# A change to a kernel

A Trainium2 kernel in Tile. Each change is traced through the code before it is run; then its result is given, and at the end why.

## The inputs

From the reference program:

~~~python
D_MODEL = 1024
BATCH = 1
SEQ = 1024
DEPTH = 1
DEC_BATCH = 8
DEC_SEQ = 4
PAST_LEN = 8192
PAGE_SIZE = 128
MLSTM_WIDTH = D_MODEL // 2
MLSTM_HEADS = 4
MLSTM_DH = MLSTM_WIDTH // MLSTM_HEADS
MLSTM_CHUNK = 64
SGU_WIDTH = D_MODEL // 4
SGU_HEADS = 4
SGU_DH = SGU_WIDTH // SGU_HEADS
SGU_CHUNK = 128
POOL_WIDTH = D_MODEL - MLSTM_WIDTH - SGU_WIDTH
POOL_WINDOWS = (2, 4, 8, 16)
POOL_GROUPS = len(POOL_WINDOWS)
POOL_DG = POOL_WIDTH // POOL_GROUPS
POOL_BUF = max(POOL_WINDOWS) - 1
PEER_HEADS = 8
PEER_NKEYS = 128
PEER_EXPERTS = PEER_NKEYS ** 2
PEER_TOPK = 16
PEER_DQ = 256
PEER_DK = PEER_DQ // 2
PEER_BLOCK = 128
ALPHA = (2 * DEPTH) ** 0.25
BETA = (8 * DEPTH) ** -0.25
LN_EPS = 1e-5
IN_COLS = 4 * MLSTM_WIDTH + 2 * MLSTM_HEADS + 2 * SGU_WIDTH + POOL_WIDTH
IN_SPLITS = [int(s) for s in np.cumsum([MLSTM_WIDTH] * 4 + [2 * MLSTM_HEADS] + [SGU_WIDTH] * 2 + [POOL_WIDTH])[:-1]]
kernel_name = 'hymba_mlstm_sgu_pool_peer_deepnorm_step'
~~~

The reference program's inputs, by name, type and shape:

~~~text
x_prompt: float32 [1, 1024, 1024]
x_sample: float32 [8, 4, 1024]
state_mlstm_C: float32 [1, 8, 4, 128, 128]
state_mlstm_n: float32 [1, 8, 4, 128]
state_mlstm_m: float32 [1, 8, 4]
state_pool: float32 [1, 8, 15, 256]
c_prompt: float32 [1, 1024]
c_sample: float32 [8, 1024]
w_ada: float32 [1, 1024, 6144]
b_ada: float32 [1, 6144]
w_in: float32 [1, 1024, 2824]
b_gate: float32 [1, 8]
mh_g: float32 [1, 512]
sgu_g: float32 [1, 256]
sgu_b: float32 [1, 256]
w_s: float32 [1, 4, 128, 128]
b_s: float32 [1, 4, 128]
w_pool: float32 [1, 4, 64, 64]
pool_scale: float32 [1, 256]
w_o: float32 [1, 1024, 1024]
ln1_g: float32 [1, 1024]
ln1_b: float32 [1, 1024]
w_pq: float32 [1, 1024, 2048]
peer_keys: float32 [1, 8, 2, 128, 128]
peer_u: float32 [1, 16384, 1024]
peer_v: float32 [1, 16384, 1024]
ln2_g: float32 [1, 1024]
ln2_b: float32 [1, 1024]
~~~

## The kernel

This version passes the check below. Parts that the changes do not touch are left out, as marked.

~~~python
from contextlib import ExitStack
import concourse.bass as bass
import concourse.tile as tile
from concourse import mybir
from concourse._compat import with_exitstack
F32 = mybir.dt.float32
F16 = mybir.dt.float16
BF16 = mybir.dt.bfloat16
I32 = mybir.dt.int32
U32 = mybir.dt.uint32
U16 = mybir.dt.uint16
AF = mybir.ActivationFunctionType
ALU = mybir.AluOpType
AX = mybir.AxisListType
P = 128
D = 1024
KD = D // P
NT = 8
NS = 32
NB = 8
H = 4
DH = 128
EPS = 1e-5
# ... lines 24 to 40 stand in the diff
PASSES = [0, 1], [2, 3, 4, 5, 6, 7, 8]
FRONT = [0, 1], [2, 3], [4, 5], [6]
BACK = [7, NT],
ND = len(DENSE) * P
# ... lines 45 to 50 stand in the diff
NCAND = sum(n for _, n in CANDS)
def _cand_blocks():
# ... lines 53 to 63 left out
def kernel_body(ctx: ExitStack, tc: tile.TileContext, A, O):
    nc = tc.nc
    mm, tr = nc.tensor.matmul, nc.tensor.transpose
    V, S = nc.vector, nc.scalar
    small = ctx.enter_context(tc.tile_pool(name="small", bufs=1))
    dram = ctx.enter_context(tc.tile_pool(name="dram", bufs=1, space=bass.MemoryType.DRAM))
    psum = ctx.enter_context(tc.tile_pool(name="psum", bufs=1, space=bass.MemoryType.PSUM))
    class Scope:
        def __init__(self, name, side=None):
            self.cm = tc.tile_pool(name=name, bufs=1, side=side)
            self.pool = self.cm.__enter__()
        def close(self):
            self.cm.__exit__(None, None, None)
        def tile(self, name, shape, dtype=F32, bufs=1, tag=None):
            return self.pool.tile(list(shape), dtype, name=name, tag=tag or name, bufs=bufs)
    cur = {"front": Scope("front"), "proj": Scope("proj"), "rows": Scope("rows", "right")}
    def fin(name, n=D):
        if "fin" in cur:
            return cur["fin"].tile(name, (P, n), F32, BUFS[n], f"fin{n}")
        return xslab(name, (P, n)) if n == D else stream(name, (P, n))
    def run(*parts):
        busy = [0.0, 0.0, 0.0]
        parts = [[0.0, i, g, None] for i, g in enumerate(parts)]
        now = 0.0
        late = False
        while parts:
            if "late" in ready and not late:
# ... lines 91 to 97 stand in the diff
            now = p[0]
            ahead = AHEAD.get(p[2].__name__, 0)
            tc.cur_priority -= ahead
            c = next(p[2], "end")
            tc.cur_priority += ahead
            if c == "end":
                parts.remove(p)
            elif c[0] == "wait":
                p[3] = c[1]
            else:
                end = now
                for e in range(3):
                    if c[e]:
                        busy[e] = max(busy[e], now) + c[e]
                        end = max(end, busy[e])
                p[0] += (end - now) * next(w for k, w in reversed(PHASES) if k is None or k in ready).get(p[2].__name__, 1.0)
    def xslab(name, shape=(P, D), dtype=F32):
        return cur["front"].tile(name, shape, dtype, BUFS["x"], "x")
    def slab(name, shape=(P, D), dtype=F32):
        return cur["front"].tile(name, shape, dtype, BUFS["s"], "s")
    def stream(name, shape=(P, D)):
        return cur["front"].tile(name, shape, F32, BUFS["ws"], "ws")
    def half(name, shape=(P, 528), dtype=F32):
        return cur["front"].tile(name, shape, dtype, BUFS["h"], "h")
    W = {}
    def bank(name, shape=(P, 512)):
        return psum.tile(list(shape), F32, name=name, tag="f", bufs=5)
    def keep(name, shape, dtype=F32, bufs=1):
        return small.tile(list(shape), dtype, name=name, tag=name, bufs=bufs)
    def work(name, shape, dtype=F32, bufs=1):
        return cur["front"].tile(name, shape, dtype, bufs)
    def load(name, src, dtype=F32, alloc=None):
        t = (alloc or work)(name, src.shape, dtype)
        nc.sync.dma_start(t, src)
        return t
    ada_d = dram.tile([9, 6 * D], F32, name="ada_d")
# ... lines 134 to 139 stand in the diff
    SH2, G1, SC2, G2 = 2048, 3072, 4096, 5120
    cT = half("cT", (P, KD, 32))
    nc.sync.dma_start(cT, A["cT"])
    ident = load("ident", A["ident"], alloc=keep)
    ce = half("ce", (P, KD, 32))
    S.activation(ce, cT, AF.Exp, scale=-1.0)
    V.tensor_scalar(ce, ce, 1.0, None, op0=ALU.add)
# ... lines 147 to 150 left out
    held = {}
    def g_ada(bi):
        cols = [c0 + e for c0 in ((0, 1024), (3072, 2048), (4096, 5120))[bi] for e in (0, 512)]
        ps = bank("ps_ada")
        ab = held[bi] = stream("adab", (P, 512))
# ... lines 156 to 202 left out
                u = cur["proj"].tile("w", (P, kk, w), F32, BUFS["w"])
# ... lines 204 to 206 left out
            u = cur["proj"].tile("w", (P, 2, kk, w), F16, BUFS["w"])
# ... lines 208 to 219 left out
        ps = ((0, 0),) if len(w) == 1 else ((0, 0), (0, 1), (1, 0))
# ... lines 221 to 226 left out
    C = {}
    def load_consts():
        W["g"] = load("w_g", A["w_g"])
        for nm in ("bgT", "cmask", "cmask_s", "id4", "mhgT", "mneg_s", "keep_s", "bmask_s"):
# ... lines 231 to 236 left out
    def load_mix_consts():
        mt = cur["proj"].tile
        C["band"] = load("band", A["band0"], alloc=mt)
        for nm in ("bandp", "band_s", "bandb_s", "psT", "wpool", "wsT", "wsT_s"):
            C[nm] = load(nm, A[nm], alloc=mt)
        for nm in ("sgu_g", "sgu_b"):
            C[nm] = mt(nm, [P, 256])
            nc.sync.dma_start(C[nm], A[nm].to_broadcast([P, 256]))
        for nm, n in (("wsT", P), ("wsT_s", NS)):
            nc.gpsimd.affine_select(out=C[nm], in_=C[nm], pattern=[[0, 4], [1, n]], compare_op=ALU.is_ge, fill=0.0,
                                    base=0, channel_multiplier=-1)
        for nm, n in (("bs", P), ("bs_s", NS)):
            b = C[nm] = mt(nm, [P, 2, n])
            for e in range(2):
                for c in range(2):
                    nc.sync.dma_start(b[64 * e:64 * e + 64, c, :], A[nm][2 * c + e:2 * c + e + 1, :].to_broadcast([64, n]))
# ... lines 253 to 257 left out
    ready = set()
    X_ = {}
    def modulated(t):
        n = NS if t == NT else P
        X = xslab("X", (P, KD, n))
        if t < NT:
            nc.sync.dma_start(X, A["xT"][t])
            for k in range(KD):
                S.activation(X[:, k, :], X[:, k, :], AF.Identity, scale=adaT[:, k % 4, 2 + k // 4, 0:1],
                             bias=adaT[:, k % 4, k // 4, 0:1])
        else:
            nc.sync.dma_start(X, A["xT_s"])
            for k in range(KD):
                x3 = X[:, k, :].rearrange("p (b i) -> p b i", b=NB)
                for a, op in ((1, ALU.mult), (0, ALU.add)):
                    V.tensor_tensor(out=x3, in0=x3,
                                    in1=adaT[:, k % 4, 2 * a + k // 4, 1:9].unsqueeze(2).to_broadcast([P, NB, 4]), op=op)
        pg = bank("pg", (P, 8))
        for k in range(KD):
# ... lines 277 to 284 stand in the diff
    def rstd_of(mv, n, g, eps=EPS):
        v = mv[:n, :, 1]
# ... lines 287 to 289 left out
        V.tensor_scalar(ve, v, eps, None, op0=ALU.add)
        V.tensor_scalar(y.bitcast(I32), ve.bitcast(I32), 1, None, op0=ALU.arith_shift_right)
        V.tensor_scalar(y.bitcast(I32), y.bitcast(I32), -1.0, float(0x5F3759DF), op0=ALU.mult, op1=ALU.add)
        for i in range(3):
            V.tensor_mul(y2, y, y)
            V.tensor_mul(y2, y2, ve)
            V.tensor_scalar(y2, y2, -0.5, 1.5, op0=ALU.mult, op1=ALU.add)
            V.tensor_mul(v if i == 2 else y, y, y2)
    def heads(a):
# ... lines 299 to 305 stand in the diff
        if j < 2:
            for h in range(H):
                product(bh[:, h, :n], t, w, slice(h * P, h * P + P))
            S.activation(dh[:, :, :n], bh[:, :, :n], AF.Copy, scale=f * DH ** -0.5 if j == 0 else f)
        else:
            product(b[:n], t, w)
# ... lines 312 to 318 stand in the diff
                d3 = d[:n, 0:512]
                S.activation(d3, b[:n], AF.Exp, scale=-f)
                S.activation(d3, d3, AF.Ln, bias=1.0)
                S.activation(d3, d3, AF.Exp, scale=-1.0)
        if t == 0:
            held[j, "qkvo"] = d
        elif j < 2:
# ... lines 326 to 345 stand in the diff
            for j, d in enumerate((qT, kT)):
                nc.sync.dma_start(heads(d[:, 0:512])[:, :, :n], heads(qkvo_d[t, :, j, :])[:, :, :n])
            V.memset(VT[:n, :, 128:129], 1.0)
            nc.sync.dma_start(VT[:n, :, 0:128], heads(qkvo_d[t, :n, 2, :]))
        qT, kT = (heads(d[:, 0:512]) for d in (qT, kT))
# ... lines 351 to 355 left out
        R = work("rows", [4, 6, P], bufs=1)
# ... lines 357 to 361 left out
        S.activation(t0, t0, AF.Exp, scale=-1.0)
        S.activation(t0, t0, AF.Ln, bias=1.0)
        V.scalar_tensor_tensor(out=lf, in0=lf, scalar=0.0, in1=t0, op0=ALU.min, op1=ALU.subtract)
        yield 1.8, 0.3, 0.5 * MB
        kb = C["keep_s"] if smp else C["ones"]
        V.tensor_tensor_scan(out=rb, data0=kb[:, :n], data1=lf, initial=0.0, op0=ALU.mult, op1=ALU.add)
# ... lines 368 to 387 left out
        V.tensor_tensor(out=seg(RT[:, 2, :n]), in0=mpb, in1=seg(rm), op=ALU.subtract)
        S.activation(RT[:, 2, :n], RT[:, 2, :n], AF.Exp)
        V.tensor_tensor(out=seg(RT[:, 1, :n]), in0=seg(RT[:, 0, :n]), in1=mend.to_broadcast([4, nb, L]), op=ALU.subtract)
        S.activation(RT[:, 1, :n], RT[:, 1, :n], AF.Exp)
        dec = work("dec", [4, nb] if smp else [4, 1], bufs=1) if not smp else work("dec_s", [4, nb])
        V.tensor_tensor(out=dec.unsqueeze(2), in0=mp.unsqueeze(2), in1=mend, op=ALU.subtract)
        S.activation(dec, dec, AF.Exp)
        mn = work("m_s" if smp else "m", [4, nb], bufs=2)
        V.tensor_tensor(out=mn.unsqueeze(2), in0=seg(rb)[:, :, L - 1:L], in1=mend, op=ALU.add)
        m_prev[t + 1] = mn
        dg = work("dg_s" if smp else "dg", [4, 4, nb], bufs=1)
        V.tensor_tensor(out=dg, in0=dec.unsqueeze(1).to_broadcast([4, 4, nb]),
                        in1=C["id4"].unsqueeze(2).to_broadcast([4, 4, nb]), op=ALU.mult)
# ... lines 401 to 409 left out
        TT = work("TT", [P, 4, 4], bufs=2)
# ... lines 411 to 426 left out
        pK = bank("pK", (P, H, P))
# ... lines 428 to 435 stand in the diff
            pi = bank("pi", (P, 2, 129))
            for j in range(2):
                mm(pi[:n, j, :], lhsT=WP[:n, 2 * hh + j, :n], rhs=VT[:n, 2 * hh + j, 0:129], start=True, stop=True)
# ... lines 439 to 442 left out
        else:
# ... lines 444 to 457 left out
            for hh in range(2):
# ... lines 459 to 462 left out
                for j in range(2):
                    h = 2 * hh + j
                    V.scalar_tensor_tensor(out=Cst[:, h, 0:129], in0=Cst[:, h, 0:129], scalar=dc[:, h:h + 1],
                                           in1=pc[:, j, :], op0=ALU.mult, op1=ALU.add)
# ... lines 467 to 483 stand in the diff
        for h in range(H):
# ... lines 485 to 501 stand in the diff
        if t == 0:
# ... lines 503 to 505 left out
        return half("YA", (P, 4, P)) if h == 0 else heads(cur["proj"].tile("out", (P, 512), F32, 2))
    def y_done(t, h, Y):
        n = NS if t == NT else P
        if t > 0:
            nc.sync.dma_start(ycat_d[t, :, 4 * h:4 * h + 4, :n], Y[:, :, :n])
        ready.add(("y", t, h))
# ... lines 512 to 524 stand in the diff
        mv = keep("mv", [P, 4, 2], bufs=2)
        for g in range(4):
            V.bn_stats(st[:n, g, :], pv4[:, g, :])
        for g in range(4):
# ... lines 529 to 536 stand in the diff
        if smp:
# ... lines 538 to 570 left out
        Y = y_tile(t, 1)
        pb = bank("pb", (P, 2, P))
        ws = C["wsT_s"] if smp else C["wsT"]
# ... lines 574 to 579 left out
        py = bank("py", (P, 2, P))
# ... lines 581 to 584 left out
        V.tensor_tensor(out=Y[:, 2:4, :n], in0=py[:, :, :n], in1=C["psT"].unsqueeze(2).to_broadcast([P, 2, n]), op=ALU.mult)
# ... lines 586 to 592 left out
        mm(pd, lhsT=C["ones"], rhs=dg.rearrange("p h b -> p (h b)"), start=True, stop=True)
# ... lines 594 to 619 left out
        V.tensor_tensor(out=nq.rearrange("p h (b i) -> p h b i", b=NB),
                        in0=qT[:, :, :n].rearrange("p h (b i) -> p h b i", b=NB),
                        in1=nT.unsqueeze(3).to_broadcast([P, H, NB, 4]), op=ALU.mult)
# ... lines 623 to 638 left out
    def bc_row(name, col, t, alloc=slab, n=D):
        s = alloc(name)
        if t < NT:
            nc.sync.dma_start(s[:, 0:n], ada_d[0:1, col:col + n].to_broadcast([P, n]))
        else:
            for i in range(4):
                nc.sync.dma_start(s[i:NS:4, 0:n], ada_d[1:9, col:col + n])
        return s
# ... lines 647 to 652 left out
    rank = keep("rank16", [P, 3, 16, 16], F16)
    for e in range(3):
# ... lines 655 to 668 stand in the diff
        for t in ts:
            for h in range(2):
                yield from wait(("y", t, h))
# ... lines 672 to 674 left out
        for e in range(2):
            for t in ts:
                py[t, e] = bank("py")
            for k in range(0, KD, 2):
                w = stream("wo", (P, 2, 512))
                nc.sync.dma_start(w, A["w_o"][k * P:(k + 2) * P, e * 512:e * 512 + 512].rearrange("(k p) c -> p k c", p=P))
                for t in ts:
                    for j in range(2):
                        mm(py[t, e][:ns[t]], lhsT=Y_[t][:, k + j, :ns[t]], rhs=w[:, j, :], start=(k + j == 0),
                           stop=(k + j == KD - 1))
                yield 1.72 * len(ts), 0, 0.5 * MB
# ... lines 686 to 692 stand in the diff
            n = ns[t]
            x = slab("x")
# ... lines 695 to 699 left out
            if t < NT:
                x2T = X2[t] = slab("x2T", (P, KD, P))
                for e in range(2):
                    pt = bank("pt", (P, 4, P))
                    for j in range(4):
                        k = 4 * e + j
                        tr(pt[:, j, :], z[t][:, k * P:(k + 1) * P], ident)
                        S.activation(x2T[:, k, :], pt[:, j, :], AF.Identity, scale=GB[:, 0, k:k + 1], bias=GB[:, 1, k:k + 1])
# ... lines 708 to 719 stand in the diff
                    pt = bank("pt", (P, 4, P))
# ... lines 721 to 725 left out
    def g_route(ts, early=False):
# ... lines 727 to 770 left out
    def g_choice(ts, early=False):
# ... lines 772 to 802 left out
        V.tensor_tensor(out=DI[:, :, 1:16], in0=TF[:, :, 1:16], in1=TF[:, :, 0:15], op=ALU.subtract)
# ... lines 804 to 817 left out
        V.tensor_tensor(out=G, in0=PV, in1=PV[:, :, 0:1].to_broadcast([n, nh, 16]), op=ALU.subtract)
# ... lines 819 to 827 left out
        V.tensor_tensor(out=GE, in0=over(PF[:, 0]), in1=steps(0), op=ALU.is_ge)
        V.tensor_tensor(out=OF, in0=GE, in1=steps(1), op=ALU.mult)
        V.tensor_tensor(out=PR[:, 0:8:2], in0=PR[:, 0:8:2], in1=GE, op=ALU.mult)
        total(OF)
        yield 0, 2.8, 0
        V.tensor_tensor(out=PF[:, 1], in0=PF[:, 0], in1=OF[:, :, 0, :], op=ALU.subtract)
        V.tensor_tensor(out=GE, in0=over(PF[:, 1]), in1=steps(2), op=ALU.is_ge)
        V.tensor_tensor(out=PR[:, 1:8:2], in0=PR[:, 1:8:2], in1=GE, op=ALU.mult)
        total(PR)
        V.scalar_tensor_tensor(out=IF, in0=PR[:, 0:8:2, 0, :], scalar=float(P), in1=PR[:, 1:8:2, 0, :], op0=ALU.mult,
                               op1=ALU.add)
# ... lines 839 to 841 left out
    scale = keep("scale", [P, 4])
# ... lines 843 to 845 left out
        S.activation(t, t, AF.Abs, scale=32.0)
        S.activation(u, u, AF.Abs)
        V.tensor_add(t, t, u)
        V.tensor_reduce(out=scale[:, 0:1], in_=t, axis=AX.X, op=ALU.max)
        e = scale[:, 0:1].bitcast(I32)
        V.tensor_scalar(e, e, 0x7F800000, None, op0=ALU.bitwise_and)
# ... lines 852 to 858 left out
    def g_x_split(i, t):
        x2T = X2[t]
        d = slab("xs", (P, 2, KD, P), F16)
# ... lines 862 to 867 stand in the diff
        if "rep" not in C:
            C["rep"] = sc.tile("rep", [P, P, BB], F16)
            V.tensor_copy(C["rep"], iota16.unsqueeze(2).to_broadcast([P, P, BB]))
        IF, G = (top[t][2][:, e].rearrange("p h j -> p (h j)") for e in range(2))
        pt = bank("ptg", (P, 2, P))
# ... lines 873 to 879 left out
        fl = sc.tile("fl", [P, P], F32, 2)
        V.tensor_copy(fx[:, 0:2, :], ix)
        V.tensor_scalar(fx[:, 2, :], pt[:, 1, :], SG_, None, op0=ALU.mult)
        V.scalar_tensor_tensor(out=fx[:, 3, :], in0=pt[:, 1, :], scalar=SG_, in1=fx[:, 2, :], op0=ALU.mult,
                               op1=ALU.subtract)
        V.tensor_copy(fl, fx[:, 3, :])
        yield 0.4, 1.0, 0
# ... lines 887 to 901 stand in the diff
                    for e in range(2):
                        mm(pg[:, j, :], lhsT=ab[:, 0, :, t4 + j], rhs=ab[:, 1 + e, :, t4 + j], start=(e == 0), stop=(e == 1))
                t0 = b * BB % TB + t4
                for e in range(2):
                    S.activation(gs[e][:, :, t0:t0 + 4].rearrange("p c t -> p t c"), pg[:, :, 64 * e:64 * e + 64], AF.Copy)
                yield 0.6, 1.1, 0.4 * MB
# ... lines 908 to 931 stand in the diff
                V.scalar_tensor_tensor(out=us[:, 1], in0=u, scalar=SU, in1=us[:, 0], op0=ALU.mult, op1=ALU.subtract)
        pv3 = A["peer_v"].rearrange("(a b) d -> a b d", b=P)
# ... lines 934 to 939 left out
        def sp_v(x):
            if x in VR:
                v = VR.pop(x)
# ... lines 943 to 959 stand in the diff
                                   op1=ALU.mult)
# ... lines 961 to 983 left out
                E[i] = cur["fin"].tile(f"e{i}", (P, D))
# ... lines 985 to 989 left out
        def end(i):
# ... lines 991 to 999 stand in the diff
        ng = nch // GROUP
# ... lines 1001 to 1014 left out
        nv = 0
        last = None
        for j, op in enumerate(ops):
            if last:
                (coef if last[0] == "s" else acc)(*last[1:])
                if last[:3] == ("o", ng - 1, 1):
# ... lines 1021 to 1031 stand in the diff
                sp_v(nv)
                ld_v(nv + 2)
                nv += 1
# ... lines 1035 to 1041 stand in the diff
    fold = load("fold", A["fold"], alloc=keep)
    it32 = half("iota128", (P, P))
# ... lines 1044 to 1052 left out
        s = cur["rows"].tile("row", (P, D), F32, NROW)
# ... lines 1054 to 1056 left out
    def u_items(t):
# ... lines 1058 to 1060 left out
        x2 = cur["rows"].tile("x2u", [P, D])
# ... lines 1062 to 1071 left out
        def step(k):
            if not smp and k % 16 == 0:
# ... lines 1074 to 1080 stand in the diff
            yield lambda k=k: step(k)
        def finish():
# ... lines 1083 to 1100 left out
    def v_items(t):
        smp = t == NT
        cT_, iT = coef[t]
        pv = [psum.tile([P, 512], F32, name=f"acc{e}", tag=f"acc{e}", bufs=1) for e in range(2)]
        nj = 8 if smp else 32
        hold = {}
        for j in range(nj):
            for q in range(4):
                def step(j=j, q=q):
# ... lines 1110 to 1121 left out
                    def use():
                        for e in range(2):
                            mm(pv[e][32 * q:32 * q + 32, :], lhsT=l, rhs=s[:, e * 512:e * 512 + 512], start=(j == 0),
                               stop=(j == nj - 1), skip_group_check=True)
                    return use
                yield step
        def finish():
# ... lines 1129 to 1141 stand in the diff
                    mm(b[:NS], lhsT=fold, rhs=fs[e], start=True, stop=True)
                    src.append(b)
# ... lines 1144 to 1149 left out
    R = {}
    def load_rows():
        for nm in ("g2", "ln1_g", "ln1_b", "ln2_g", "ln2_b"):
            R[nm] = cur["fin"].tile("r_" + nm, (P, D))
            nc.sync.dma_start(R[nm], (ada_d[0:1, G2:G2 + D] if nm == "g2" else A[nm]).to_broadcast([P, D]))
    def alpha_x1(x, n):
        V.scalar_tensor_tensor(out=x[:n], in0=x[:n], scalar=ALPHA, in1=R["ln1_g"][:n], op0=ALU.mult, op1=ALU.mult)
        V.scalar_tensor_tensor(out=x[:n], in0=R["ln1_b"][:n], scalar=ALPHA, in1=x[:n], op0=ALU.mult, op1=ALU.add)
    ahead = {}
    def g_ahead(t):
# ... lines 1160 to 1162 left out
        ahead[t] = x, bc_row("g2s", G2, t, lambda nm: cur["fin"].tile(nm, (P, D))) if t == NT else R["g2"]
        yield
        yield
        alpha_x1(x, n)
# ... lines 1167 to 1193 stand in the diff
            V.scalar_tensor_tensor(out=x1[:n], in0=x1[:n], scalar=ALPHA, in1=r[:n], op0=ALU.mult, op1=ALU.mult)
            V.tensor_add(z[:n, c], z[:n, c], x1[:n])
# ... lines 1196 to 1198 left out
        for e in range(2):
            c = slice(e * 512, e * 512 + 512)
            r = par_row("ln2_g", c)
            V.tensor_mul(z[:n, c], z[:n, c], r[:n])
            r = par_row("ln2_b", c)
# ... lines 1204 to 1212 stand in the diff
        cur["build"] = Scope("build")
        ready.add("build")
# ... lines 1215 to 1220 stand in the diff
        cur["build"].close()
        cur["front"].close()
        cur["dense"] = Scope("dense")
        cur["fin"] = Scope("fin")
        cur["front"] = Scope("late")
        ready.add("late")
        BUFS["ws"] = 2
        BUFS["s"] = 5
        BUFS["t"] = 2
        dense = g_dense(cur["dense"])
        while "last" not in ready:
            yield next(dense)
        flush(0)
        cur["front"].close()
# ... lines 1235 to 1245 stand in the diff
            for t in ts:
                if j == 0:
# ... lines 1248 to 1255 left out
    def g_even():
        for t in range(0, NT + 1, 2):
            yield from g_rec(t)
    def g_odd():
        for t in range(1, NT, 2):
            yield from g_rec(t)
    def g_gates():
        yield from wait("build")
        for i, t in enumerate(DENSE):
            yield from wait(("routed", t))
# ... lines 1266 to 1272 stand in the diff
    def g_mixed():
        yield from wait(("ada", 2))
        before = None
        for ts in FRONT:
            if before:
                yield from wait(("routing", before[0]))
            yield from g_mix(ts)
            ready.add(("mixed", ts[0]))
            before = ts
        yield from wait("late")
        for ts in BACK:
            yield from g_mix(ts)
            ready.add(("mixed", ts[0]))
            yield from wait(("routed", ts[-1]))
    def g_routed():
        for ts in FRONT + BACK:
            yield from wait(("mixed", ts[0]))
            ready.add(("routing", ts[0]))
            yield from g_route(ts, early=(ts[0] == 0))
    def g_chosen():
        for ts in list(FRONT) + list(BACK):
            yield from wait(("scored", ts[0]))
            yield from g_choice(ts, early=(ts[0] == 0))
            if ts == FRONT[-1]:
# ... lines 1297 to 1308 stand in the diff
        nu = nv = iu = iv = 0
        soon = iter(())
        done = []
        while todo or us or vs or done:
            if us is None and todo and (todo[0], 0) in ready and len(done) < 2:
                t = todo.pop(0)
                us, iu = list(u_items(t)), 0
                nu = len(us) - 1
            if vs is None and done:
                vs, iv = list(v_items(done[0])), 0
                nv = len(vs) - 1
# ... lines 1320 to 1341 stand in the diff
                if R and iv >= nv - 24 and iv % 4 == 0:
# ... lines 1343 to 1349 stand in the diff
                yield from wait(need or (todo[0], 0))
# ... lines 1351 to 1358 stand in the diff
_OUTS = {
# ... lines 1360 to 1430 left out
def kernel(**inputs):
# ... lines 1432 to 1434 left out
    nc = bacc.Bacc("TRN2", target_bir_lowering=False, num_devices=1)
# ... lines 1436 to 1442 stand in the diff
    Cp = o["C_p"]
# ... lines 1444 to 1452 left out
~~~

## The check

Each version is built for the chip and then run in the instruction-level simulator with its race detector on. The run must end, and the outputs must be finite and agree with the reference within bounds. A version can fail by a data race, a semaphore race, a deadlock, NaN or inf, wrong values, a read of memory that it has not written, or a refusal by the build. The simulator fills memory that was never written with NaN and refuses most reads of bytes that still belong to an earlier tile. Tile gives a tile its slot at its first write; tiles of one tag take their slots in the order in which the code first writes them, while other ready work may be reordered; a deadlock over slots is found when the kernel is built. The race detector takes semaphore waits and drains, with what follows from them, as order. Queue order serves between TensorE's matmuls and transposes, except in the row-tile case below; on another engine it does not order a compute instruction's write after an earlier compute instruction's read, whatever the distance. It also counts as data races, when nothing orders them, two engines on one PSUM bank and 32-partition quadrant, reads included; two matmuls from different row tiles of one tiling mode into one bank and quadrant; and two Pool instructions in which different Q7 cores both read or both write the same 16 partitions, the cores being counted from each operand's start partition. A wait on an engine's compute instruction covers its earlier compute instructions. Most reads of SBUF or PSUM bytes last written under another tensor's name are refused, padding included.

## Change 1, to the kernel above

~~~diff
--- before.py
+++ after.py
@@ -24,17 +24,23 @@
 ALPHA = 2.0 ** 0.25
 FAR = 1.0e4
 LOW = -3.0e38
-BUFS = {"ws": 3, "x": 2, "s": 6, "h": 8, "w": 3, "t": 4, D: 1, D // 2: 2}
+BUFS = {"ws": 5, "x": 2, "s": 6, "h": 8, "w": 3, "t": 4, D: 1, D // 2: 2}
 LAG = 4
-AHEAD = {}
-AHEAD_U, AHEAD_V, AHEAD_F = 0, 0, 4000
+AHEAD = {"g_mixed": 1000, "g_routed": 1000, "g_even": 1000, "g_odd": 1000}
+SPLIT = 1
+COND = "ada", 0
+EARLY = "proj", "gate"
+LATE = 0
+HOLD = {}
+AHEAD_S, AHEAD_U, AHEAD_V, AHEAD_F = 2000, 2000, 2000, 4000
+NORM, NORM4, KWA, MHA = 0, 0, 0, 0
 PHASES = (
     (None, {"g_main": 1.0, "g_even": 0.7, "g_odd": 0.7, "g_mixed": 0.5, "g_routed": 0.5, "g_gather": 0.7}),
     (("routed", 0), {"g_main": 1.0, "g_even": 0.6, "g_odd": 0.6, "g_mixed": 0.6, "g_routed": 0.6, "g_gather": 0.5}),
     ("build", {"g_gates": 0.7, "g_even": 0.5, "g_odd": 0.5, "g_mixed": 0.5, "g_routed": 0.5, "g_gather": 0.7}),
     ("late", {"g_gather": 0.8}),
 )
-NROW = 7
+NROW = 5
 MB = 2.78
 GATHERED = (0, 1, 6, 7, NT)
 DENSE = (2, 3, 4, 5)
@@ -45,6 +51,7 @@
 TB = 32
 BB = 16
 NL = 6
+PRE = [4 * g + 3 for g in range(32)]
 GROUP = 4
 SW, SU, SV, SG_, SC = 2.0 ** 8, 2.0 ** 8, 2.0 ** 6, 2.0 ** 12, 0.25
 CANDS = [(j, 16 // (j + 1)) for j in range(16)]
@@ -91,7 +98,7 @@
                 late = True
                 now = max(busy)
                 for x in parts:
-                    x[0] = now
+                    x[0] = now if x[2].__name__ == "g_gather" else now + LATE
             p = min(x for x in parts if x[3] is None or x[3] in ready)
             if p[3] is not None:
                 p[0], p[3] = max(p[0], now), None
@@ -134,6 +141,7 @@
     ycat_d = dram.tile([NT + 1, P, KD, P], F32, name="ycat_d")
     G_d = dram.tile([ND // TB, P, P, TB], F32, name="G_d")
     qkvo_d = dram.tile([NT + 1, P, 4, 512], F32, name="qkvo_d")
+    sd_d = dram.tile([max(len(PRE), 1), P, ND], F32, name="sd_d")
     xd_d = dram.tile([len(DENSE), P, 2, KD, P], F16, name="xd_d")
     x1_d = dram.tile([NT + 1, P, D], F32, name="x1_d")
     x2_d = dram.tile([NT + 1, P, D], F32, name="x2_d")
@@ -277,8 +285,8 @@
             mm(pg[:n, :], lhsT=X[:, k, :n], rhs=W["g"][:, k, :], start=(k == 0), stop=(k == KD - 1))
         S.activation(gates[:n, t, :], pg[:n, :], AF.Copy)
         X_[t] = [X]
-        if t not in PASSES[0]:
-            d = cur["proj"].tile(f"X{t}", (P, 2, KD, n), F16)
+        if SPLIT or t not in PASSES[0]:
+            d = cur["proj"].tile(f"X{t if t > 1 else 6 + t}", (P, 2, KD, n), F16)
             X_[t] = [d[:, 0], d[:, 1]]
             S.activation(d[:, 0], X, AF.Copy)
             V.tensor_sub(d[:, 1], X, d[:, 0])
@@ -299,7 +307,7 @@
         return a.rearrange("p (h c) -> p h c", h=H)
     def g_proj(t, j, w):
         n = NS if t == NT else P
-        f = 1.0 if t in PASSES[0] else 1.0 / SW
+        f = 1.0 / SW if SPLIT or t not in PASSES[0] else 1.0
         d = half("QKVO"[j]) if t == 0 else cur["proj"].tile("out", (P, 512), F32, 2)
         b = bank("pj")
         dh, bh = heads(d[:, 0:512]), heads(b)
@@ -312,7 +320,7 @@
             if j == 2 and t == 0:
                 d4 = heads(d)
                 V.memset(d4[:, :, 128:129], 1.0)
-                S.activation(d4[:, :, 0:128], bh, AF.Copy)
+                S.activation(d4[:, :, 0:128], bh, AF.Copy, scale=f)
             elif j == 2:
                 S.activation(d[:n], b[:n], AF.Copy, scale=f)
             else:
@@ -326,20 +334,20 @@
             nc.sync.dma_start(heads(qkvo_d[t, :, j, :])[:, :, :n], dh[:, :, :n])
         else:
             nc.sync.dma_start(qkvo_d[t, :n, j, :], d[:n])
-        if j == 3:
-            ready.add(("proj", t))
-        yield 6.9 if t in PASSES[0] else 5.2, 0, 0.25 * MB
+        if j >= 2:
+            ready.add((("proj", "gate")[j - 2], t))
+        yield 5.2 if SPLIT or t not in PASSES[0] else 6.9, 0, 0.25 * MB
     gates = work("gates", [P, NT + 1, 8])
     def g_rec(t):
         if t > 0:
             yield from wait(("state", t - 1))
-        yield from wait(("proj", t))
+        yield from wait((EARLY[t > 1], t))
         smp = t == NT
         n = NS if smp else P
         nb = NB if smp else 1
         L = n // nb
         if t == 0:
-            qT, kT, VT, SG = (held.pop((j, "qkvo")) for j in range(4))
+            qT, kT, VT = (held.pop((j, "qkvo")) for j in range(3))
             VT = heads(VT)
         else:
             qT, kT, VT = half("Q"), half("K"), half("VT", (P, H, 132))
@@ -428,8 +436,12 @@
         for h in range(H):
             tr(pK[:n, h, :], kT[:, h, :n], ident)
         KW = half("KW", (P, 512))
-        V.tensor_tensor(out=KW[:n, :].rearrange("p (h d) -> p h d", h=H), in0=pK[:n],
-                        in1=TT[:n, 1, :].unsqueeze(2).to_broadcast([n, H, P]), op=ALU.mult)
+        if KWA:
+            for h in range(H):
+                S.activation(KW[:n, h * P:h * P + P], pK[:n, h], AF.Copy, scale=TT[:n, 1, h:h + 1])
+        else:
+            V.tensor_tensor(out=KW[:n, :].rearrange("p (h d) -> p h d", h=H), in0=pK[:n],
+                            in1=TT[:n, 1, :].unsqueeze(2).to_broadcast([n, H, P]), op=ALU.mult)
         yield 0.9, 0.6, 0
         HN = half("HN", (P, H, 132))
         for hh in range(2):
@@ -467,17 +479,18 @@
             if t == NT - 1:
                 nc.sync.dma_start(O["C_p"], Cst[:, :, 0:129])
             yield 0.9, 0.9, 0
+        ready.add(("state", t))
+        yield from wait(("gate", t))
         if t > 0:
             SG = half("SG")
             nc.sync.dma_start(SG[:n, 0:512], qkvo_d[t, :n, 3, :])
+        else:
+            SG = held.pop((3, "qkvo"))
         SG = SG[:n, 0:512]
-        ready.add(("state", t))
         dn = work("dn", [P, 4], bufs=1)
         V.scalar_tensor_tensor(out=dn[:n], in0=HN[:n, :, 128], scalar=-1.0, in1=TT[:n, 3, :], op0=ALU.mult, op1=ALU.max)
         V.tensor_tensor(out=dn[:n], in0=dn[:n], in1=HN[:n, :, 128], op=ALU.max)
         V.reciprocal(dn[:n], dn[:n])
-        V.tensor_tensor(out=HN[:n, :, 0:128], in0=HN[:n, :, 0:128], in1=dn[:n].unsqueeze(2).to_broadcast([n, H, 128]),
-                        op=ALU.mult)
         yield 0, 1.2, 0
         st = keep("st", [P, 4, 6], bufs=2)
         mv = keep("mv", [P, 4, 2], bufs=2)
@@ -485,17 +498,22 @@
             V.bn_stats(st[:n, h, :], HN[:n, h, 0:128])
         for h in range(H):
             V.bn_aggr(mv[:n, h, :], st[:n, h, :])
+        for _ in range(2):
+            V.tensor_mul(mv[:n, :, 1], mv[:n, :, 1], dn[:n])
         rstd_of(mv, n, 4)
-        for h in range(H):
-            V.tensor_scalar(HN[:n, h, 0:128], HN[:n, h, 0:128], mv[:n, h, 0:1], mv[:n, h, 1:2], op0=ALU.subtract,
-                            op1=ALU.mult)
+        V.tensor_mul(mv[:n, :, 1], mv[:n, :, 1], dn[:n])
+        normalize4(HN[:n, :, 0:128], HN[:n, :, 0:128], mv[:n])
         V.tensor_tensor(out=HN[:n, :, 0:128], in0=HN[:n, :, 0:128], in1=SG.rearrange("p (h d) -> p h d", h=H), op=ALU.mult)
         yield 0, 3.8, 0
         Y = y_tile(t, 0)
         pa = bank("pa", (P, H, P))
         for h in range(H):
             tr(pa[:, h, :n], HN[:n, h, 0:128], ident[:n, :n])
-        V.tensor_tensor(out=Y[:, :, :n], in0=pa[:, :, :n], in1=C["mhgT"].unsqueeze(2).to_broadcast([P, 4, n]), op=ALU.mult)
+        if MHA:
+            for h in range(H):
+                S.activation(Y[:, h, :n], pa[:, h, :n], AF.Copy, scale=C["mhgT"][:, h:h + 1])
+        else:
+            V.tensor_tensor(out=Y[:, :, :n], in0=pa[:, :, :n], in1=C["mhgT"].unsqueeze(2).to_broadcast([P, 4, n]), op=ALU.mult)
         y_done(t, 0, Y)
         yield 0.5, 0.6, 0
     def y_tile(t, h):
@@ -512,13 +530,13 @@
     def g_mixers(t, wvp, wu):
         smp = t == NT
         n = NS if smp else P
-        f = 1.0 if t in PASSES[0] else 1.0 / SW
+        f = 1.0 / SW if SPLIT or t not in PASSES[0] else 1.0
         mt = cur["proj"].tile
         pvp = bank("pvp")
         product(pvp[:n, :], t, wvp)
         pin[t] = work("pin", [P, 256], F32, 2)
         S.activation(pin[t][:n], pvp[:n, 256:512], AF.Copy, scale=f)
-        yield 6.9 if t in PASSES[0] else 5.2, 0, 0
+        yield 5.2 if SPLIT or t not in PASSES[0] else 6.9, 0, 0
         VN = mt("VN", [P, 4, 64])
         pv4 = pvp[:n, 0:256].rearrange("p (g d) -> p g d", g=4)
         st = keep("st", [P, 4, 6], bufs=2)
@@ -529,8 +547,7 @@
             V.bn_aggr(mv[:n, g, :], st[:n, g, :])
         rstd_of(mv, n, 4, EPS / f ** 2)
         vn = VN[:n]
-        for g in range(4):
-            V.tensor_scalar(vn[:, g, :], pv4[:, g, :], mv[:n, g, 0:1], mv[:n, g, 1:2], op0=ALU.subtract, op1=ALU.mult)
+        normalize4(vn, pv4, mv[:n])
         vf = vn.rearrange("p g d -> p (g d)")
         V.tensor_mul(vf, vf, C["sgu_g"][:n])
         V.tensor_add(vf, vf, C["sgu_b"][:n])
@@ -655,14 +672,32 @@
         nc.sync.dma_start(rk[:, e % 2], A["rank"][e:e + 1, :].to_broadcast([P, 256]))
         V.tensor_copy(rank[:, e].rearrange("p r j -> p (r j)"), rk[:, e % 2])
     X2 = {}
-    def ln_rows(z, n):
+    def normalize(out, x, mv):
+        if NORM and "fin2" not in ready:
+            V.scalar_tensor_tensor(out=mv[:, 0:1], in0=mv[:, 0:1], scalar=-1.0, in1=mv[:, 1:2], op0=ALU.mult, op1=ALU.mult)
+            S.activation(out, x, AF.Identity, scale=mv[:, 1:2], bias=mv[:, 0:1])
+        else:
+            V.tensor_scalar(out, x, mv[:, 0:1], mv[:, 1:2], op0=ALU.subtract, op1=ALU.mult)
+    def normalize4(out, x, mv):
+        if NORM4:
+            V.scalar_tensor_tensor(out=mv[:, :, 0], in0=mv[:, :, 0], scalar=-1.0, in1=mv[:, :, 1], op0=ALU.mult, op1=ALU.mult)
+        for h in range(H):
+            if NORM4:
+                S.activation(out[:, h], x[:, h], AF.Identity, scale=mv[:, h, 1:2], bias=mv[:, h, 0:1])
+            else:
+                V.tensor_scalar(out[:, h], x[:, h], mv[:, h, 0:1], mv[:, h, 1:2], op0=ALU.subtract, op1=ALU.mult)
+    def ln_rows(z, n, gb=None):
         st = keep("st", [P, 4, 6], bufs=2)
         mv = keep("mv", [P, 4, 2], bufs=2)
         for e in range(2):
             V.bn_stats(st[:n, e, :], z[:n, e * 512:e * 512 + 512])
         V.bn_aggr(mv[:n, 0, :], st[:n, 0:2, :])
         rstd_of(mv[:, 0:1, :], n, 1)
-        V.tensor_scalar(z[:n], z[:n], mv[:n, 0, 0:1], mv[:n, 0, 1:2], op0=ALU.subtract, op1=ALU.mult)
+        if gb:
+            V.scalar_tensor_tensor(out=z[:n], in0=z[:n], scalar=mv[:n, 0, 0:1], in1=gb[0][:n], op0=ALU.subtract, op1=ALU.mult)
+            V.scalar_tensor_tensor(out=z[:n], in0=z[:n], scalar=mv[:n, 0, 1:2], in1=gb[1][:n], op0=ALU.mult, op1=ALU.add)
+        else:
+            normalize(z[:n], z[:n], mv[:n, 0])
     def g_mix(ts):
         ns = {t: NS if t == NT else P for t in ts}
         py, z = {}, {}
@@ -686,7 +721,8 @@
             for t in ts:
                 if t not in z:
                     z[t] = slab("z")
-                g = bc_row("g1", G1 + e * 512, t, stream, 512)
+                if t == ts[0] or t == NT:
+                    g = bc_row("g1", G1 + e * 512, t, stream, 512)
                 V.tensor_mul(z[t][:ns[t], e * 512:e * 512 + 512], py[t, e][:ns[t]], g[:ns[t], 0:512])
         for t in ts:
             Y_.pop(t)
@@ -708,12 +744,21 @@
                 yield 1.8, 0, 0
             if t in DENSE:
                 yield from g_x_split(DENSE.index(t), t)
+            elif t < NT:
+                x2 = slab("x2")
+                for e in range(2):
+                    pt = bank("pt", (P, 4, P))
+                    for j in range(4):
+                        tr(pt[:, j, :], x2T[:, 4 * e + j, :], ident)
+                    S.activation(x2[:, e * 512:e * 512 + 512], pt.rearrange("p j c -> p (j c)"), AF.Copy)
+                nc.sync.dma_start(x2_d[t], x2)
+                yield 1.8, 0, 0.5 * MB
             else:
                 for col, op in ((SC2, ALU.mult), (SH2, ALU.add)):
                     r = bc_row("sc2", col, t)
                     V.tensor_tensor(out=z[t][:n], in0=z[t][:n], in1=r[:n], op=op)
                 nc.sync.dma_start(x2_d[t, :n, :], z[t][:n])
-                yield 0, 2.3, 1.5 * MB
+                yield 0, 2.3, 0.5 * MB
             if t == NT:
                 x2T = X2[t] = slab("x2T", (P, KD, P))
                 for e in range(2):
@@ -862,6 +907,7 @@
         S.activation(d[:, 0], x2T, AF.Copy, scale=scale[:, 0:1])
         V.scalar_tensor_tensor(out=d[:, 1], in0=x2T, scalar=scale[:, 0:1], in1=d[:, 0], op0=ALU.mult, op1=ALU.subtract)
         nc.sync.dma_start(xd_d[i], d)
+        ready.add(("split", t))
         yield 0, 1.2, 0.5 * MB
     def g_weights(i, t):
         sc = cur["build"]
@@ -887,15 +933,15 @@
         for b in range(P // BB):
             ab = sc.tile("ab", [P, 3, P, BB], F16, 2)
             f = [fx[:, j, b * BB:b * BB + BB].unsqueeze(1).to_broadcast([P, P, BB]) for j in range(4)]
-            eq = sc.tile("eq", [P, P, BB], F16)
+            eq = ab[:, 2]
             V.tensor_tensor(out=ab[:, 0], in0=C["rep"], in1=f[0], op=ALU.is_equal)
             V.tensor_tensor(out=eq, in0=C["rep"], in1=f[1], op=ALU.is_equal)
             V.tensor_tensor(out=ab[:, 1], in0=eq, in1=f[2], op=ALU.mult)
-            V.tensor_tensor(out=ab[:, 2, :, NL:], in0=eq[:, :, NL:], in1=f[3][:, :, NL:], op=ALU.mult)
+            V.tensor_tensor(out=eq[:, :, NL:], in0=eq[:, :, NL:], in1=f[3][:, :, NL:], op=ALU.mult)
             for j in range(NL):
-                S.activation(ab[:, 2, :, j], eq[:, :, j], AF.Copy, scale=fl[:, b * BB + j:b * BB + j + 1])
+                S.activation(eq[:, :, j], eq[:, :, j], AF.Copy, scale=fl[:, b * BB + j:b * BB + j + 1])
             if b * BB % TB == 0:
-                gs = [sc.tile("gs", [P, 64, TB], F32, 3) for _ in range(2)]
+                gs = [sc.tile("gs", [P, 64, TB], F32, 2) for _ in range(2)]
             for t4 in range(0, BB, 4):
                 pg = bank("pgm", (P, 4, P))
                 for j in range(4):
@@ -908,24 +954,54 @@
             if (b + 1) * BB % TB == 0:
                 for e in range(2):
                     nc.sync.dma_start(G_d[i * (P // TB) + b * BB // TB, :, 64 * e:64 * e + 64, :], gs[e])
+    def scores(ps, us, xd):
+        m = 0
+        for a, b in ((0, 0), (0, 1), (1, 0)):
+            for k in range(KD):
+                mm(ps, lhsT=us[a][:, k, :], rhs=xd[:, :, b, k, :], start=(m == 0), stop=(m == 23))
+                m += 1
+    def g_pre():
+        yield from wait("build")
+        for t in DENSE:
+            yield from wait(("split", t))
+        cur["xd"] = Scope("xd", "right")
+        xd = cur["xd"].tile("xd", [P, len(DENSE), 2, KD, P], F16)
+        C["xd"] = xd
+        for i in range(len(DENSE)):
+            nc.sync.dma_start(xd[:, i], xd_d[i])
+        for i, n in enumerate(PRE):
+            u = xslab("up", (P, KD, P))
+            nc.sync.dma_start(u, A["peer_uT"][n])
+            us = [half("us", (P, KD, P), F16) for _ in range(2)]
+            S.activation(us[0], u, AF.Copy, scale=SU)
+            V.scalar_tensor_tensor(out=us[1], in0=u, scalar=SU, in1=us[0], op0=ALU.mult, op1=ALU.subtract)
+            ps = bank("psd", (P, len(DENSE), P))
+            scores(ps, us, xd)
+            o = half("so", (P, ND))
+            S.activation(o, ps.rearrange("p i t -> p (i t)"), AF.Copy)
+            nc.sync.dma_start(sd_d[i], o)
+            yield 5.15, 1.1, 0.75 * MB
+        ready.add("pre")
     def g_dense(sc):
         nch = P
         npair = GROUP // 2
         U, US, GL, PS, COEF, VR, VS, ACC, PO = ({} for _ in range(9))
-        xd = sc.tile("xd", [P, len(DENSE), 2, KD, P], F16)
-        nc.sync.dma_start(xd, xd_d.rearrange("i p a k t -> p i a k t"))
+        xd = C["xd"]
         for i in range(len(DENSE)):
             ACC[i] = sc.tile(f"acc{i}", [P, D])
         def ld_g(q):
             if q < nch // 4:
                 w = GL[q] = sc.tile("g8", [P, ND // TB, 4, TB], F32, 2)
                 nc.sync.dma_start(w, G_d[:, :, 4 * q:4 * q + 4, :].rearrange("b p c t -> p b c t"))
-        def ld_u(n):
-            if n < nch:
+        todo = [n for n in range(nch) if n not in PRE]
+        def ld_u(i):
+            if i < len(todo):
+                n = todo[i]
                 U[n] = sc.tile("u", [P, KD, P], F32, 2)
                 nc.sync.dma_start(U[n], A["peer_uT"][n])
-        def sp_u(n):
-            if n < nch:
+        def sp_u(i):
+            if i < len(todo):
+                n = todo[i]
                 u = U.pop(n)
                 us = US[n] = sc.tile("us", [P, 2, KD, P], F16, 2)
                 S.activation(us[:, 0], u, AF.Copy, scale=SU)
@@ -943,17 +1019,21 @@
                 vs = VS[x] = sc.tile("vs", [P, 2, 2, 512], F16, 2 * npair)
                 S.activation(vs[:, 0], v, AF.Copy, scale=SV)
                 V.scalar_tensor_tensor(out=vs[:, 1], in0=v, scalar=SV, in1=vs[:, 0], op0=ALU.mult, op1=ALU.subtract)
+        def ld_s(n):
+            if n in PRE:
+                PS[n] = sc.tile("act", [P, ND], F32, 3)
+                nc.sync.dma_start(PS[n], sd_d[PRE.index(n)])
         def mm_s(n):
             us = US.pop(n)
-            ps = PS[n] = bank("psd", (P, len(DENSE), P))
-            m = 0
-            for a, b in ((0, 0), (0, 1), (1, 0)):
-                for k in range(KD):
-                    mm(ps, lhsT=us[:, a, k, :], rhs=xd[:, :, b, k, :], start=(m == 0), stop=(m == 23))
-                    m += 1
+            PS[n] = bank("psd", (P, len(DENSE), P))
+            scores(PS[n], (us[:, 0], us[:, 1]), xd)
         def coef(n):
-            ps = PS.pop(n).rearrange("p i t -> p (i t)")
-            t = sc.tile("act", [P, ND], F32, 2)
+            ps = PS.pop(n)
+            if n in PRE:
+                t = ps
+            else:
+                ps = ps.rearrange("p i t -> p (i t)")
+                t = sc.tile("act", [P, ND], F32, 3)
             S.activation(t, ps, AF.Gelu, scale=scale[:, 1:2])
             t3 = t.rearrange("p (b t) -> p b t", t=TB)
             V.scalar_tensor_tensor(out=t3, in0=t3, scalar=scale[:, 2:3], in1=GL[n // 4][:, :, n % 4, :], op0=ALU.mult,
@@ -991,9 +1071,7 @@
             z = ACC[i]
             V.tensor_mul(z, z, R["g2"])
             V.tensor_add(z, z, E[i])
-            ln_rows(z, P)
-            V.tensor_mul(z, z, R["ln2_g"])
-            V.tensor_add(z, z, R["ln2_b"])
+            ln_rows(z, P, (R["ln2_g"], R["ln2_b"]))
             nc.sync.dma_start(O["y_p"][DENSE[i] * P:(DENSE[i] + 1) * P, :], z)
         E = {}
         more = ready_end()
@@ -1021,11 +1099,14 @@
                     end(last[3])
             if op[0] == "s":
                 n = op[1]
-                ld_u(n + 2)
                 if n % 4 == 1:
                     ld_g(n // 4 + 1)
-                mm_s(n)
-                sp_u(n + 1)
+                ld_s(n + 1)
+                if n not in PRE:
+                    i = todo.index(n)
+                    ld_u(i + 2)
+                    mm_s(n)
+                    sp_u(i + 1)
             else:
                 out(*op[1:])
             if j >= len(ops) - 8 or (op[-1] % 2 and (op[0] == "o" or n < GROUP)):
@@ -1035,7 +1116,12 @@
             if j > len(ops) - 60 and j % 3 == 0:
                 next(more, None)
             last = op
-            yield (5.15, 1.77 + 2.2, 3.7) if op[0] == "s" else (2.58, 0.66, 0)
+            if op[0] == "o":
+                yield 2.58, 0.66, 0
+            elif op[1] in PRE:
+                yield 0, 2.9, 3.0
+            else:
+                yield 5.15, 1.77 + 2.2, 3.7
         acc(*last[1:])
         end(last[3])
         yield 0, 5, 0
@@ -1074,7 +1160,7 @@
                 V.tensor_copy(ii[:, k:k + 16], IF[:, k:k + 16])
             s = gather("peer_u", ii[:, k:k + 1])
             def use():
-                V.tensor_tensor_reduce(out=s, in0=s, in1=x2, scale=1.0, scalar=0.0, op0=ALU.mult, op1=ALU.add,
+                V.scalar_tensor_tensor(out=s, in0=s, scalar=1.0, in1=x2, op0=ALU.mult, op1=ALU.mult,
                                        accum_out=sv[:, k:k + 1])
             return use
         for k in range(NS if smp else P):
@@ -1129,13 +1215,10 @@
             src = pv
             if smp:
                 src = []
-                if R:
-                    f = cur["fin"].tile("zf", (P, D))
-                    fs = [f[:, 0:512], f[:, 512:1024]]
-                else:
-                    fs = [fin("fsum", 512) for _ in range(2)]
+                f = cur["rows"].tile("row", (P, D), F32, NROW)
+                fs = [f[:, 0:512], f[:, 512:1024]]
                 for e in range(2):
-                    V.tensor_copy(fs[e], pv[e])
+                    (S.activation(fs[e], pv[e], AF.Copy) if e else V.tensor_copy(fs[e], pv[e]))
                 yield 0, 1.2, 0
                 for e in range(2):
                     b = bank("pfold")
@@ -1167,27 +1250,25 @@
         yield
     def g_finish(t, n, src):
         x, g2 = ahead.pop(t)
-        z = cur["fin"].tile("zf", (P, D))
+        z = cur["rows"].tile("row", (P, D), F32, NROW) if t == NT else cur["rows"].tile("z", (P, D))
         for e in range(2):
             c = slice(e * 512, e * 512 + 512)
             V.tensor_mul(z[:n, c], src[e][:n], g2[:n, c])
         yield 0, 1.2, 0
         V.tensor_add(z[:n], z[:n], x[:n])
         yield 0, 1.2, 0
-        ln_rows(z, n)
-        yield 0, 3, 0
-        V.tensor_mul(z[:n], z[:n], R["ln2_g"][:n])
-        yield 0, 1.2, 0
-        V.tensor_add(z[:n], z[:n], R["ln2_b"][:n])
+        ln_rows(z, n, (R["ln2_g"], R["ln2_b"]))
+        yield 0, 4.2, 0
         nc.sync.dma_start(O["y_s"] if t == NT else O["y_p"][t * P:(t + 1) * P, :], z[:n])
         yield 0, 1.2, 1.5
     def finish_tile(t, n, src):
-        z = bc_row("g2", G2, t, fin)
+        z = cur["rows"].tile("z", (P, D))
+        for e in range(2):
+            S.activation(z[:n, e * 512:e * 512 + 512], src[e][:n], AF.Copy)
         for e in range(2):
             c = slice(e * 512, e * 512 + 512)
-            V.tensor_mul(z[:n, c], src[e][:n], z[:n, c])
-        for e in range(2):
-            c = slice(e * 512, e * 512 + 512)
+            r = bc_row("g2", G2 + e * 512, t, lambda nm: fin(nm, 512), 512)
+            V.tensor_mul(z[:n, c], z[:n, c], r[:n, 0:512])
             x1 = fin("x1f", 512)
             nc.sync.dma_start(x1[:n], x1_d[t, :n, c])
             r = par_row("ln1_g", c)
@@ -1204,9 +1285,8 @@
             V.tensor_add(z[:n, c], z[:n, c], r[:n])
         nc.sync.dma_start(O["y_s"] if t == NT else O["y_p"][t * P:(t + 1) * P, :], z[:n])
     def g_main():
+        yield from g_ada(0)
         load_consts()
-        load_mix_consts()
-        yield from g_ada(0)
         for ts in PASSES:
             yield from g_first(ts)
         cur["proj"].close()
@@ -1215,6 +1295,7 @@
         for t in DENSE:
             yield from wait(("weights", t))
         yield from wait("chosen")
+        yield from wait("pre")
         for t in (NT - 1, NT):
             yield from wait(("y", t, 0))
         flush(0)
@@ -1235,11 +1316,12 @@
         cur["fin"].close()
         cur["fin"] = Scope("fin2")
         load_rows()
-        with tc.manual_schedule():
-            yield from dense
+        yield from dense
     def g_first(ts):
-        split = ts is not PASSES[0]
+        split = SPLIT or ts is not PASSES[0]
         w = load_block(0, split=split)
+        if ts is PASSES[0]:
+            load_mix_consts()
         for j in range(4):
             wn = load_block(j * 512 + 512 if j < 3 else 2312, split=split)
             yield 0, 4.5 if split else 0, 2 * MB
@@ -1266,7 +1348,7 @@
             yield from g_weights(i, t)
             ready.add(("weights", t))
     def g_cond():
-        yield from wait(("ada", 0))
+        yield from wait(COND)
         yield from g_ada(1)
         yield from g_ada(2)
         yield from g_scale()
@@ -1297,12 +1379,14 @@
                 ready.add("chosen")
         ready.add("last")
     pend = []
+    def sooner(ahead, f):
+        tc.cur_priority -= ahead
+        r = f()
+        tc.cur_priority += ahead
+        return r
     def flush(n):
         while len(pend) > n:
-            ahead, use = pend.pop(0)
-            tc.cur_priority -= ahead
-            use()
-            tc.cur_priority += ahead
+            sooner(*pend.pop(0))
     def g_gather():
         todo = list(GATHERED)
         t = us = vs = None
@@ -1320,22 +1404,22 @@
             need = None
             if us:
                 need = ("routed", t) if iu == nu else (t, 7 if t == NT else iu // 16)
-            if us and need in ready and (not vs or iu * nv <= 1.4 * iv * nu):
+            if us and need in ready and (not vs or iu * nv <= 1.4 * (iv - HOLD.get(t, 0) * nv) * nu):
                 if iu == nu:
                     flush(0)
-                    tc.cur_priority -= AHEAD_F
-                    us[-1]()
-                    tc.cur_priority += AHEAD_F
+                    sooner(AHEAD_F, us[-1])
                     us = None
                     done.append(t)
                     continue
-                pend.append((AHEAD_U, us[iu]()))
+                pend.append((AHEAD_U, sooner(AHEAD_S, us[iu])))
                 iu += 1
                 c = 0, 1.14, 1.46
             elif vs:
                 if iv == nv:
                     flush(0)
-                    yield from vs[-1]()
+                    end = vs[-1]()
+                    while (x := sooner(AHEAD_F, lambda: next(end, None))):
+                        yield x
                     vs = None
                     done.pop(0)
                     continue
@@ -1343,7 +1427,7 @@
                     if iv == nv - 24:
                         soon = g_ahead(done[0])
                     next(soon, None)
-                pend.append((AHEAD_V, vs[iv]()))
+                pend.append((AHEAD_V, sooner(AHEAD_S, vs[iv])))
                 iv += 1
                 c = 0.43, 0, 1.46
             else:
@@ -1351,8 +1435,8 @@
                 continue
             flush(LAG)
             yield c
-    run(g_main(), g_even(), g_odd(), g_gates(), g_cond(), g_mixed(), g_routed(), g_chosen(), g_gather())
-    for nm in ("fin", "dense", "rows"):
+    run(g_main(), g_even(), g_odd(), g_gates(), g_pre(), g_cond(), g_mixed(), g_routed(), g_chosen(), g_gather())
+    for nm in ("fin", "dense", "xd", "rows"):
         cur[nm].close()
 def wait(key):
     yield "wait", key
@@ -1436,7 +1520,7 @@
     arrays = _arrays(np, inputs)
     A = {k: nc.dram_tensor(f"in_{k}", v.shape, F32, kind="ExternalInput").ap() for k, v in arrays.items()}
     O = {k: nc.dram_tensor(f"out_{k}", s, F32, kind="ExternalOutput").ap() for k, s in _OUTS.items()}
-    with tile.TileContext(nc) as tc:
+    with tile.TileContext(nc, schedule_with_timeline_sim=True) as tc:
         kernel_body(tc, A, O)
     r = run_bass_kernel_spmd(nc, [{f"in_{k}": v for k, v in arrays.items()}], core_ids=[0]).results[0]
     o = {k: np.asarray(r[f"out_{k}"]) for k in _OUTS}
~~~

### Trace

1. The hunks, in order.
- Constants: tag `ws` gets 5 slots, `NROW` drops to 5; `SPLIT`, `PRE` and priorities are new.
- `sd_d` is a new DRAM tile.
- `modulated`/`g_proj`/`g_mixers`: t = 0, 1 use the fp16 split, with tags X6 and X7.
- `g_rec`: SG is fetched after `("state", t)`, and `dn` is folded into the statistics.
- `ln_rows` gains `gb`. `g_mix` shares g1 and rebuilds x2 by transposes.
- `g_weights`: `eq` lives in `ab[:, 2]`, and `gs` has 2 slots.
- `g_pre` is new, with pool `xd` on the right. `g_dense` reads PRE scores through tag `act` with 3 slots.
- `u_items` uses `scalar_tensor_tensor` with `accum_out`.
- Finishes use `rows` tags `row` and `z`; `manual_schedule` goes; the context gets a timeline flag.

2. Split for t = 0, 1. Tag X6 serves t = 0 and t = 6, X7 serves 1 and 7, all with shape (P,2,8,128). `PASSES[1]` starts after `g_first(PASSES[0])` has been emitted, so the later first write waits only for products already emitted. Scaling: Q and K use f, V at t = 0 now has `scale=f`, V at t > 0 had it, O uses `scale=-f`, `pin` uses f, and the SGU epsilon is `EPS / f ** 2`. Weights come split because `split = SPLIT or ...`. The value 1/SW undoes the weight scaling, as it does for t ≥ 2. Consistent.

3. Constants moved: `load_mix_consts` runs in the first pass after `load_block(0)`. Its tables, `band`, `wsT`, `bs`, `psT`, `wpool` and the SGU rows among them, are used by the mixers. `W["g"]` is loaded before `modulated`. Whether the omitted `g_ada` or `g_scale` lines use C is not printed.

4. `g_rec` keys. j=2 adds `("proj", t)` and j=3 adds `("gate", t)`. t = 0 starts after V and pops three held tiles; after `wait(("gate", 0))` it pops key 3, stored by `held[j, "qkvo"] = d` before the ready mark. t = 1 reads `qkvo_d` slots 0 to 2 (written) and slot 3 after its gate. No read comes ahead of its writer.

5. Could tag `h` (8 slots) jam, now that HN(t) waits for an SG allocated later? The worst printed mix is HN(0), then Q, K, VT, WP, KW, HN of t=1: 7 if WP is in this tag, and O(0) makes 8. Q to KW of t=1 free themselves through the products for HN(1) and the `Cst` update, all emitted before SG(1). rec(t+2) shares a generator with rec(t), so it cannot add a third set. `g_pre` allocates `us`, `us` and `so` with no yield between them, so its three depend on nothing later in the tag. No cycle appears, though the omitted `half` calls are not countable.

6. `dn` algebra: variance times dn twice, rstd, then times dn gives dn/sqrt(var·dn²+eps); the mean is that of the unscaled HN, and (HN−mean) times it equals the old result. `normalize4` slices `[n,128]` with `[n,1]` scalars of one dtype. Closed for values.

7. g1 sharing: ts=[7,8] loads for 7, and again for NT; [0,1] loads once per e, and both rows are the same prompt modulation. `g` exists before use because ts[0] always loads.

8. x2 for t = 0, 1, 6, 7: `x2T` is (feature, token) after GB; four fp32 transposes fill one 2 KiB bank and an ACT copy writes 512 columns, so both halves of `x2` are written before `x2_d[t]`. Slab needs: z, z, x, x2T, x2 against two row slabs before. The late group has 5 slots: z7, z8, x, x2T7, x2, and then x frees after its own addition. The count of fresh slabs does not rise.

9. `g_weights`: `eq` is written over all of `ab[:, 2]`, read for `ab[:, 1]`, then multiplied in place; columns 0..5 go to ACT and 6..15 to VectorE. The ACT write must follow the read for `ab[:, 1]`; these are tracked accesses of one tile, so a semaphore is made. In-place operands coincide exactly. `gs` with 2 slots: the next pair waits for both DMAs, emitted at the end of the second b.

10. `g_pre`. Sizes: `us` is 8·128·2 = 2048 B and `so` 512·4 = 2048 B within 2112; `up` is 4096 B. `scores` issues m = 0..23, with start at 0 and stop at 23. `split` is marked for t = 2..5, which FRONT reaches before `late`; main waits for `pre` before it closes `front`. Pool `xd` sits above `rows` on the right and is closed before it.

11. `g_dense` by hand. `todo` = 0,1,2,4,5,6,... n=0: i=0, loads todo[2]=2, splits todo[1]=1. n=2: i=2, loads 5, splits 4, and `ld_s(3)` fills an `act` slot. n=3: no matmul; `coef(3)` takes t = the loaded tile. n=4: i=3, US[4] is present. The last, n=127, is in PRE, loaded at 126; `ld_s(128)` does nothing. `ld_g` fires at n%4==1, never in PRE. The initial loads are omitted, but indices 0 and 1 equal chunk numbers. `act` order is act3 (DMA), act2, act4: at most three are live, and each is consumed within its `coef`. `sd_d[PRE.index(n)]` was written with the same enumeration.

12. Rows: `LAG` is 4 and a gather is allocated while 4 uses are pending, so up to 5 rows can be in flight and `NROW` is 5. The sixth follows a flushed use. Does a sample finish overflow? `flush(0)` runs before `vs[-1]()`, so `f` and z fit. No jam.

13. `finish_tile`: z halves are copied by ACT from the accumulators, then multiplied by 512-wide g2 rows; for NT, `bc_row` writes 32 rows and `[:n]` reads 32. `ln_rows` with gb gives ((z−mean)·g)·rstd+b. The `while (x := ...)` loop stops on None; the printed yields are nonempty tuples.

14. `scalar_tensor_tensor` with `accum_out`: product (s·1)·x2 with the accumulator expected to add. The Trainium skill does not say which reduction this form uses. A sum is the plain meaning; a product would be wrong values.

15. Space: `ws` +8192 and `NROW` −8192 cancel; `z` +4096; in build, xd +16384 against eq −4096 and gs −8192. That is +8192 in build; late, `act` +2048 with a fin2 `zf` removed. The total cannot be formed from the printed lines.

16. Without `manual_schedule` the scheduler may reorder dense work, but slots and waits are still generated from accesses. `schedule_with_timeline_sim=True` is a constructor flag whose existence is unseen.

17. Weighing: no certain fault was found. Remaining risks are space in build, a slot jam in `h`, and the accumulator meaning. The riskiest new access is the five-deep row gather, closed by `flush(LAG)` after each append. The forecast is a pass.

Verdict before the run: it passes the check (chance of passing: 76 in 100).

### Result

The version passed the check.

## Why change 1 passed

A near version deadlocked:

~~~text
DeadlockException: Deadlock detected!
Tile w_1051 (needed by I-1054, InstActivation from kernel.py::221) is waiting for a slot of tag 'w' (without tag= or offset=, a tile's tag is its name) of pool 'proj' (bufs=3); all of that tag's slots are held by w_1024, w_1033, w_1042.
Tile X7_2213 (needed by I-2214, InstActivation from kernel.py::291) is waiting for a slot of tag 'X7' (without tag= or offset=, a tile's tag is its name) of pool 'proj' (bufs=1); all of that tag's slots are held by X7_1088.
Tile CT_s_6971 (needed by I-6972, InstDMACopy from kernel.py::617) is waiting for a slot of tag 'x' of pool 'front' (bufs=2); all of that tag's slots are held by X_2193, X_2407.
[cut]
~~~

From that version to this one:

~~~diff
--- before.py
+++ after.py
@@ -36,5 +36,5 @@
 NORM, NORM4, KWA, MHA = 0, 0, 0, 0
 PHASES = (
-    (None, {"g_main": 0.96, "g_even": 0.72, "g_odd": 0.72, "g_mixed": 0.5, "g_routed": 0.5, "g_gather": 0.66}),
+    (None, {"g_main": 1.0, "g_even": 0.7, "g_odd": 0.7, "g_mixed": 0.5, "g_routed": 0.5, "g_gather": 0.7}),
     (("routed", 0), {"g_main": 1.0, "g_even": 0.6, "g_odd": 0.6, "g_mixed": 0.6, "g_routed": 0.6, "g_gather": 0.5}),
     ("build", {"g_gates": 0.7, "g_even": 0.5, "g_odd": 0.5, "g_mixed": 0.5, "g_routed": 0.5, "g_gather": 0.7}),
@@ -43,9 +43,9 @@
 NROW = 5
 MB = 2.78
-GATHERED = (0,5,6,7,NT)
-DENSE = (1,2,3,4)
-PASSES = [0],[1,2,3,4,5,6,7,8]
-FRONT = [0],[1,2],[5],[3,4]
-BACK = [6,7],[NT]
+GATHERED = (0, 1, 6, 7, NT)
+DENSE = (2, 3, 4, 5)
+PASSES = [0, 1], [2, 3, 4, 5, 6, 7, 8]
+FRONT = [0, 1], [2, 3], [4, 5], [6]
+BACK = [7, NT],
 ND = len(DENSE) * P
 TB = 32
~~~

The easiest place to break is the new shared tag `f"X{t if t > 1 else 6 + t}"`: token tile 1 takes tag X7, the tag of tile 7, and that tag has one slot. The line that keeps it right is `PASSES = [0, 1], [2, 3, 4, 5, 6, 7, 8]`. `for ts in PASSES: yield from g_first(ts)` emits every product of tile 1 before `modulated` first writes tile 7, so the slot's release depends only on earlier work. X6, for tiles 0 and 6, is parted the same way.

The near version has `PASSES = [0],[1,2,3,4,5,6,7,8]`, so tiles 1 and 7 share a pass. Its message says X7_2213 waits while X7_1088 holds the tag's only slot. The other edge is the `w` tag: w_1051 waits behind three held weight tiles. The likely cycle is that tile 1's later products need later weights, the held weights still have tile 7's products as readers, and those need X7_2213. CT_s_6971, waiting on tag `x`, is likely downstream.

The deciding rule, a slot given at first write in code order and deadlock found at build, comes from the check's statement; the message confirms the slots.

The trace in hindsight. Step 2 decided it: tile 7's first write "waits only for products already emitted", because tiles 1 and 7 fall in different passes. That is the true protection.

The recounts hold: `PRE` ends at 127, xd takes 16384 bytes, build grows by 8192 bytes, and up to 5 rows can be in flight in the row tag. Step 17 named the row gather as riskiest, while the near run's message points at the X7 tag.

Steps 3, 5, 11 and 15 left parts open on omitted lines; steps 14 and 16 rested on a plain meaning and an unseen flag. The pass settles space, the `h` slots, the accumulator form in the simulator and the flag. It settles nothing about the accumulator on a chip.

To carry over. When a change folds two loop indices onto one single-slot tag, check against the loop's grouping that the first index's last reader is emitted before the second's first write. Recheck it when the grouping constant changes, following any weight tag that links the readers.
